# A change to a kernel

A Trainium2 kernel in raw Bass. Each change is traced through the code before it is run; then its result is given, and at the end why.

## The inputs

From the reference program:

~~~python
D_MODEL = 1024
BATCH = 1
SEQ = 256
DEPTH = 2
HEAD_DIM = 64
ROPE_THETA = 10000.0
Q_BLOCK = 128
LN_EPS = 1e-5
A_HEADS = 4
A_KV_RANK = 128
A_IDX_HEADS = 4
A_IDX_DIM = 64
A_TOPK_MAX = 256
B_HEADS = 4
B_BLOCK = 256
B_TOPK_BLOCKS = 3
C_HEADS = 8
C_KV_HEADS = 2
C_WINDOW = 128
N_BRANCH = 3
A_W = A_HEADS * HEAD_DIM
B_W = B_HEADS * HEAD_DIM
C_W = C_HEADS * HEAD_DIM
MIX_W = A_W + B_W + C_W
IN_SIZES = (A_W, A_KV_RANK, A_IDX_HEADS * A_IDX_DIM, A_IDX_DIM, A_IDX_HEADS,
            B_W, B_W, B_W,
            C_W, C_KV_HEADS * HEAD_DIM, C_KV_HEADS * HEAD_DIM,
            N_BRANCH * D_MODEL)
N_IN = sum(IN_SIZES)
N_EXPERTS = 16
N_GROUPS = 4
EXPERTS_PER_GROUP = N_EXPERTS // N_GROUPS
TOP_K = 2
D_EXPERT = 512
DN_ALPHA = (2 * DEPTH) ** 0.25
DN_BETA = (8 * DEPTH) ** -0.25
CHUNK = 64
N_BRANCHES = 3
BRANCH_WIDTH = 512
SB_HEADS = 8
SB_HEAD_DIM = BRANCH_WIDTH // SB_HEADS
CONV_CHANNELS = BRANCH_WIDTH
CONV_WIDTH = 31
GLA_HEADS = 4
GLA_GATE_RANK = 16
def setup_inputs(seed=0):
    out = dict(first_inputs(seed))
    for name, value in second_inputs(seed + 1).items():
        if name != "x":
            out[name + "_2"] = value
    return out
def setup_inputs(seed=0):
    import zlib
    import numpy as np
    out = dict(_drawn_inputs(seed))
    spreads = {}
    factors = {'c_sinks': 4.986, 'conv_ln_b_2': 4.765, 'gla_b_alpha_2': 8.0}
    for name, (base, spread) in spreads.items():
        noise = np.random.default_rng([zlib.crc32(name.encode()), seed]).standard_normal(out[name].shape)
        drawn = base * np.exp(spread * noise) if base else spread * noise
        out[name] = __import__('jax').numpy.asarray(drawn.astype(out[name].dtype))
    for name, factor in factors.items():
        out[name] = (out[name] * factor).astype(out[name].dtype)
    return out
~~~

## The kernel

This version passes the check below. Parts that the changes do not touch are left out, as marked.

~~~python
from contextlib import ExitStack
import concourse.bass as bass
from concourse import mybir
F32 = mybir.dt.float32
F32R = mybir.dt.float32r
I32 = mybir.dt.int32
ALU = mybir.AluOpType
ACT = mybir.ActivationFunctionType
AX = mybir.AxisListType
P = 128
DM = 1024
TT = 2
DEPTH = 2
DH = 64
# ... lines 15 to 21 left out
RING = 3
UNIT = 2048
HALF = UNIT // 2
AHEAD = 5
# ... lines 26 to 40 left out
FB = DFF // 256
# ... lines 42 to 56 left out
    def value(self, scale=1, more=0):
        v = self.const * scale + more
        for reg, step in self.terms:
            v = reg * (step * scale) + v
        return v
# ... lines 62 to 64 left out
    def slot(self, n):
        return self.const % n
# ... lines 67 to 99 left out
    for i, (grp, tt) in enumerate(groups):
        here = dict(grp=grp, tt=tt, n=i)
        last = i == len(groups) - 1
# ... lines 103 to 121 left out
PLAN1, T_AFTER_MIX1 = plan_mixer1()
# ... lines 123 to 143 left out
    t, g, s, steps, fills, done = 4, 2, 0, [], {("proj", 0): 0}, 0
# ... lines 145 to 257 left out
    earlier = np.where(k < q, 0.0, NEG)
# ... lines 259 to 263 left out
    parts = {
        "ident": np.eye(P),
        "mask_causal": np.concatenate([zero, causal], axis=1),
        "mask_window": np.concatenate([band, causal], axis=1),
        "mask_earlier": np.concatenate([zero, earlier], axis=1),
        "rope": np.concatenate([rope[0], rope[1]], axis=1),
# ... lines 270 to 282 left out
def build(nc, d, const_at, stacks=2):
    d_const, out = d["shape_constants"], d["out_0_dram"]
    n_const = d_const.shape[1]
    with ExitStack() as ctx:
        def sb(name, shape, dt=F32, scope=ctx):
            return scope.enter_context(nc.sbuf_tensor(name, shape, dt))
        def sem(name):
            return ctx.enter_context(nc.semaphore(name))
        g_bank = [ctx.enter_context(nc.psum_tensor(f"g_bank{i}", [P, 512], F32)) for i in range(4)]
# ... lines 292 to 295 left out
        w_hi = sb("w_hi", [P, RING, UNIT], F32R)
        w_lo = sb("w_lo", [P, RING, UNIT], F32R)
# ... lines 298 to 300 left out
        gains = sb("gains", [P, 2, DM])
# ... lines 302 to 306 left out
        mean_sq = sb("mean_sq", [P, TT, 2])
# ... lines 308 to 372 left out
        ffn_y = sb("ffn_y", [P, TT, DM], scope=ffn)
        ffn_junk = sb("ffn_junk", [P, DM], scope=ffn)
        ffn_silu = sb("ffn_silu", [P, TT, 256], scope=ffn)
        ffn_hid = sb("ffn_hid", [P, TT, 256], scope=ffn)
        ffn_t_hi = sb("ffn_t_hi", [P, 2, 2, TT * P], F32R, scope=ffn)
        ffn_t_lo = sb("ffn_t_lo", [P, 2, 2, TT * P], F32R, scope=ffn)
        w_end_hi = sb("w_end_hi", [P, UNIT], F32R, scope=ffn)
        w_end_lo = sb("w_end_lo", [P, UNIT], F32R, scope=ffn)
# ... lines 381 to 399 left out
        mix_y = gate2[:, :, 2 * DM:3 * DM]
        mix_junk = proj[:, 1, 3 * DM:4 * DM]
# ... lines 402 to 429 left out
        hi_ready, lo_ready, w_used = sem("hi_ready"), sem("lo_ready"), sem("w_used")
        g_free = [sem(f"g_free{i}") for i in range(4)]
# ... lines 432 to 439 left out
        gate_ready, merged_ready, var_ready, rstd_ready, out_ready, row_out = (
            sem(n) for n in ("gate_ready", "merged_ready", "var_ready", "rstd_ready", "out_ready", "row_out"))
# ... lines 442 to 463 left out
        tile_up_ready, tile_silu_ready, tile_hid_ready, tile_t_ready = (
            sem(n) for n in ("tile_up_ready", "tile_silu_ready", "tile_hid_ready", "tile_t_ready"))
# ... lines 466 to 470 left out
        def unit_is_used(eng, u):
            eng.wait_ge(w_used, u.value(2, 2 * RING + 2))
        def half_is_split(u, h):
            nc.tensor.wait_ge(lo_ready, u.value(2, 2 * RING + 1 + h))
        def split_hi(u, h, skipped=0):
            place = u + h // 2
            nc.scalar.wait_ge(w_used, u.value(2, 1 + h - 2 * RING * skipped))
            nc.scalar.wait_ge(landed[half_slot(u, h)], place.turn(RING).value(32, 32))
            nc.scalar.activation(half_of(w_hi, u, h), half_of(w_raw, u, h), ACT.Copy).then_inc(hi_ready, 1)
        def split_lo(u, h):
            nc.vector.wait_ge(hi_ready, u.value(2, 1 + h))
            nc.vector.tensor_tensor(half_of(w_lo, u, h), half_of(w_raw, u, h), half_of(w_hi, u, h).bitcast(F32),
                                    ALU.subtract).then_inc(lo_ready, 1)
        ASIDE, END = (w_aside_hi, w_aside_lo), (w_end_hi, w_end_lo)
# ... lines 485 to 494 left out
            def ahead(u, k=0):
                split(u, 2 * k + AHEAD)
                split(u, 2 * k + AHEAD + 1)
            return ahead
        def mm3(dst, a_hi, a_lo, b_hi, b_lo, first, last):
            nc.tensor.matmul(dst, a_hi, b_hi, start=first, stop=False)
            nc.tensor.matmul(dst, a_hi, b_lo, start=False, stop=False)
            return nc.tensor.matmul(dst, a_lo, b_hi, start=False, stop=last)
        def g_wait(f):
            nc.tensor.wait_ge(g_free[f.slot(4)], f.turn(4).value(1, 1))
            return g_bank[f.slot(4)]
# ... lines 506 to 552 left out
        def norm_first(src, dst, tt, gain, gains_at, times=1):
# ... lines 554 to 561 left out
            for kq in range(2):
                cols = slice(kq * 512, (kq + 1) * 512)
# ... lines 564 to 566 left out
        def norm_second(dst, tt, norm, bias, halves=range(2)):
# ... lines 568 to 570 left out
            for kq in halves:
                cols = slice(kq * 512, (kq + 1) * 512)
# ... lines 573 to 596 left out
        def ffn_fills(f):
            return [[f + (4 + 2 * tt + nb) for nb in range(2)] for tt in range(TT)]
        s_tiles = [s_bank[:, tt * 512:(tt + 1) * 512] for tt in range(TT)]
        def first_tiles(f):
# ... lines 601 to 606 stand in the diff
            at = layer1(l, rho)
            return dict(u=at["u"] + U_LAYER, g=at["g"] + G_LAYER, t=at["t"] + T_LAYER, s=at["s"] + S_LAYER)
        def group_steps(part):
            if part == "start":
# ... lines 611 to 650 left out
        def _(sp):
            sp.dma_start(const[:, 0:P], d_const[:, 0:P]).then_inc(const_in, 16)
            sp.dma_start(x[:, 0, :], d["x"][:, 0:P, :].rearrange("a p n -> p (a n)")).then_inc(x_in, 16)
            def load(u, src, n=512, k=4):
                s = u.slot(RING)
                dst = w_raw[:, s, :].rearrange("p (k n) -> p k n", k=k)[:, :, 0:n]
# ... lines 657 to 718 left out
                    def down(u, w, j):
                        src = d[f"{w}_w_down_2"][bass.ds(l, 1), bass.ds(j * 256, 256), :]
                        load(u, src.rearrange("a (k p) n -> p (a k) n", p=P), DM, 2)
# ... lines 722 to 832 left out
        def _(act):
# ... lines 834 to 878 left out
            for l in range(DEPTH):
# ... lines 880 to 926 left out
                for st in PLAN1:
# ... lines 928 to 932 left out
                    elif kind == "gate":
# ... lines 934 to 936 left out
                        if half and h:
                            unit_is_used(act, u + k)
                            for tt in range(TT):
                                b = (f + (12 + 2 * n + tt)).slot(4)
                                act.activation(gate[:, tt, n * 512:(n + 1) * 512], g_bank[b][:, :], ACT.Tanh, scale=0.5).then_inc(g_free[b], 1)
# ... lines 942 to 950 left out
                    elif kind == "exp":
# ... lines 952 to 955 left out
                        for h in range(4):
                            act.activation(pr[:, h, :], sc[:, h, :], ACT.Exp, bias=neg_max[:, i % 2, h:h + 1],
                                           accum_out=row_sum[:, i % 2, h:h + 1])
# ... lines 959 to 968 left out
                for k in range(4):
                    ahead(u + 22, k)
                    if k == 2:
# ... lines 972 to 989 stand in the diff
                    rnd = done + r
# ... lines 991 to 1002 left out
            for l in range(DEPTH):
                first, mixer, second = layer2(l, done)
                def in_root(i, n, junk):
                    act.wait_ge(x_ready, 3 * l + (2 * DEPTH + 1 + i))
                    for tt in range(TT):
                        act.activation(junk, x[:, tt, :], ACT.Square, scale=DM ** -0.5, accum_out=mean_sq[:, tt, 0:1])
                        act.drain()
                    act.sem_inc(square_ready, 1)
                    act.wait_ge(var_ready, At(8 + n, (l, 11)).value(1, 1))
                    act.activation(rstd_in[:, :], rstd_in[:, :], ACT.Sqrt)
# ... lines 1013 to 1023 stand in the diff
                def feed_forward(at, i, n, w, t_next):
                    u, f, t = at["u"], at["g"], at["t"]
                    in_root(i, n, ffn_junk[:, :])
                    def silu_tile(tt, bank):
                        act.activation(ffn_silu[:, tt, :], bank[:, 0:256], ACT.Silu, scale=rstd_in[:, tt:tt + 1])
# ... lines 1029 to 1058 left out
                    d9, d10, end = u + (U_FFN - 2), u + (U_FFN - 1), u + U_FFN
                    t10, fills = t + (2 + 2 * FB), ffn_fills(f)
# ... lines 1061 to 1068 left out
                    for h in range(2):
                        split_hi_to(END, d10, h)
# ... lines 1071 to 1073 left out
                    act.drain().then_inc(tile_silu_ready, 1)
                    hid_tile(t10, 0, 1)
# ... lines 1076 to 1083 stand in the diff
                    silu_tile(1, s_tiles[1])
                    act.drain().then_inc(up_silu_ready, 1)
                    hid_tile(t10 + 1, 1, 1)
                    split_hi(end, 2)
                    act.activation(root_of[:, :], c("ones", 0, 1), ACT.Sqrt)
# ... lines 1089 to 1096 stand in the diff
                    split_hi(end, 4)
                feed_forward(first, 0, 0, 0, mixer["t"])
                u, f, t = mixer["u"], mixer["g"], mixer["t"]
                in_root(1, 3, mix_junk)
                def proj_out(i, fill):
                    blk = PROJ2_ORDER[i]
                    unit_is_used(act, u + UNITS2.index(("proj", i, 1)))
                    for tt in range(TT):
                        b = (f + (fill + tt)).slot(4)
                        act.activation(proj[:, tt, blk * 512:(blk + 1) * 512], g_bank[b][:, :],
                                       {4: ACT.Sigmoid, 7: ACT.Silu}.get(blk, ACT.Copy),
                                       scale=rstd_in[:, tt:tt + 1]).then_inc(g_free[b], 1)
# ... lines 1109 to 1118 left out
                for st in PLAN2:
# ... lines 1120 to 1124 left out
                    elif kind == "lr_out":
                        unit_is_used(act, u + UNITS2.index(("lr", 0, 0)))
                        b = (f + st["fill"]).slot(4)
                        act.activation(lr_t[:, :], g_bank[b][0:16, 0:TT * P], ACT.Copy).then_inc(g_free[b], 1)
                        act.drain().then_inc(lr_t_ready, 1)
                        act.sem_inc(g_free[(f + (st["fill"] + 1)).slot(4)], 1)
# ... lines 1131 to 1152 left out
                    elif kind == "gate_out":
# ... lines 1154 to 1157 left out
                        for tt in range(TT):
                            b = (f + (st["fill"] + tt)).slot(4)
                            act.activation(gate2[:, tt, n * 512:(n + 1) * 512], g_bank[b][:, :], ACT.Tanh,
                                           scale=rstd_half[:, tt:tt + 1]).then_inc(g_free[b], 1)
# ... lines 1162 to 1200 left out
                    elif kind == "gla_q":
                        tf = t + st["t"]
                        act.wait_ge(t_ready, tf.value(1, 1))
                        for v in range(2):
                            act.activation(lin_qt[:, v, :, :], t_bank[tf.slot(2)][:, :].rearrange("p (h n) -> p h n", h=2), ACT.Copy,
                                           scale=c("chunk_of", v, v + 1))
# ... lines 1207 to 1222 left out
                    elif kind == "gla_out":
# ... lines 1224 to 1233 left out
                        for tt in range(TT):
                            for h in range(4):
                                act.activation(gla_o[:, tt, h * P:(h + 1) * P], gla_o[:, tt, h * P:(h + 1) * P], ACT.Copy,
                                               scale=mean_sq8[:, tt, h:h + 1])
# ... lines 1238 to 1247 left out
                split_hi(u + 37, 0)
                ahead(u + 35)
                act_xt(t + (T_AFTER_MIX2 + 4), 2, MERGED[1])
                end, fills = u + 39, mix_fills(f)
                split_hi(u + 38, 1)
# ... lines 1253 to 1266 stand in the diff
                feed_forward(second, 2, 8, 1, None if l == DEPTH - 1 else layer2(l + 1, done)[0]["t"])
        @block.tensor
        def _(pe):
            pe.sem_inc(w_used, 2 * RING)
# ... lines 1271 to 1282 left out
            def idle_products(bank, n):
                for _ in range(n):
                    pe.transpose(bank[:, 0:P], ident, ident)
            def x_quads(t, rows_before, tt, idle=0):
                for kq in range(2):
                    if kq == 0:
                        idle_products(t_wait(t + 2 * tt), idle)
                    pe.wait_ge(row_ready, rows_before + (2 * tt + kq + 1))
                    bank = t_wait(t + (2 * tt + kq))
                    for j in range(4):
                        last = pe.transpose(bank[:, j * P:(j + 1) * P], x[:, tt, (4 * kq + j) * P:(4 * kq + j + 1) * P], ident)
                    last.then_inc(t_ready, 1)
            for l in range(DEPTH):
# ... lines 1296 to 1298 left out
                if l == 0:
                    idle_products(t_wait(t), 10)
# ... lines 1301 to 1304 left out
                for tt in range(TT):
                    bank = g_wait(f + tt)
                    if tt == 0:
                        idle_products(bank, 8 if l else 24)
                    for half in range(2):
                        uu = u + half
# ... lines 1311 to 1421 left out
                def merged_quads(blk):
                    pe.wait_ge(merged_ready, 2 * l + (blk + 1))
                    for tt in range(TT):
                        bank = t_wait(t + (T_AFTER_MIX1 + 2 * blk + tt))
# ... lines 1426 to 1428 left out
                def out_unit(half, blk, tts):
                    uu = u + (26 + 2 * half + blk)
                    s = uu.slot(RING)
                    for h in range(2):
                        half_is_split(uu, h)
                        for tt in tts:
                            ff = f + (36 + 2 * blk + tt)
                            bank = g_bank[ff.slot(4)] if half or h else g_wait(ff)
                            for k in (2 * h, 2 * h + 1):
                                kk = 4 * half + k
                                last = mm3(bank[:, :], xt_hi[:, kk, tt * P:(tt + 1) * P], xt_lo[:, kk, tt * P:(tt + 1) * P],
                                           w_hi[:, s, k * 512:(k + 1) * 512], w_lo[:, s, k * 512:(k + 1) * 512], kk == 0, kk == 7)
                        if TT - 1 in tts:
                            last.then_inc(w_used, 1)
                    return last
                for blk in range(2):
                    for half in range(2):
                        uu = u + (22 + 2 * blk + half)
                        s = uu.slot(RING)
                        for h in range(2):
                            half_is_split(uu, h)
                            br, first, stop = ((h, True, True), (2, h == 0, h == 1))[half]
                            for tt in range(TT):
                                ff = f + (24 + 6 * blk + 2 * br + tt)
                                bank = g_wait(ff) if first else g_bank[ff.slot(4)]
                                for k in (2 * h, 2 * h + 1):
                                    kk = 8 * half + k
                                    last = mm3(bank[:, :], xt_hi[:, kk, tt * P:(tt + 1) * P], xt_lo[:, kk, tt * P:(tt + 1) * P],
                                               w_hi[:, s, k * 512:(k + 1) * 512], w_lo[:, s, k * 512:(k + 1) * 512],
                                               first and k == 2 * h, stop and k == 2 * h + 1)
                            last.then_inc(w_used, 1)
                        if blk == 1 and half == 0:
                            merged_quads(0)
# ... lines 1462 to 1481 stand in the diff
                    part = slice(tt * P, (tt + 1) * P)
                    for k in range(8):
                        last = mm3(s_bank[0:NE, part], wr_hi[:, k, :], wr_lo[:, k, :], xt_hi[:, k, part], xt_lo[:, k, part], k == 0, k == 7)
                last.then_inc(s_ready, 1)
                pe.wait_ge(router_t_ready, l + 1)
                bank = t_wait(t + (T_AFTER_MIX1 + 8))
# ... lines 1488 to 1491 left out
                idle_products(g_wait(spare), 16)
                pe.wait_ge(in_grp_ready, l + 1)
                bank = t_wait(t + (T_AFTER_MIX1 + 9))
# ... lines 1495 to 1497 left out
                idle_products(g_wait(spare), 18)
                R = rounds_loop(pe, 1, l + 1)
                with pe.Fori(0, R) as r:
                    at_r = in_round(l, done + r)
                    rnd = done + r
                    def run(part, g):
                        count = plus(At(0, (rnd, 16)), 0, g, 4)
                        for what, e, half, place in walk(part, at_r, g):
                            if what == "gather":
                                src = g if part == "start" else g + 1
                                pe.wait_ge(first_onehot_ready if part == "start" else onehot_ready, done + l + (r + 1))
# ... lines 1509 to 1541 left out
                            else:
# ... lines 1543 to 1549 left out
                                for h in range(2):
                                    half_is_split(place, h)
                                    if what == "down":
                                        for nb in range(2):
                                            kk, c0 = 2 * half + h, h * DM + nb * 512
# ... lines 1555 to 1566 left out
                    for groups in (range(NG - 1), (NG - 1,)):
                        pe.wait_ge(y_ready, 4 * rnd + (groups[-1] + 1))
                        for i in range(4):
                            tt, nb = i // 2, i % 2
# ... lines 1571 to 1581 left out
            for l in range(DEPTH):
# ... lines 1583 to 1590 left out
                def first_units(u, src, t, i, n_xt, bank_of):
                    if l == 0 and i == 0:
                        idle_products(t_wait(t), 64)
                    if l + i == 0:
                        xt_quads(src, t, i, 0)
                    for tt in range(TT):
                        bank = bank_of(tt)
                        for half in range(2):
                            uu = u + half
                            s = uu.slot(RING)
                            pe.wait_ge(xt_ready, XT_ALL2 * l + (2 * 10 + n_xt + 2 * tt + half + 1))
                            for h in range(2):
# ... lines 1603 to 1607 left out
                                if tt == TT - 1:
                                    last.then_inc(w_used, 1)
                                elif half == 1 and h == 0:
                                    xt_quads(src, t, i, 1)
                def feed_forward(at, i, w, n_xt, nxt):
                    u, f, t, s0 = at["u"], at["g"], at["t"], at["s"]
                    q0 = At(w * FB, (l, 2 * FB))
                    def gate_up(uj, sj, halves=(0, 1), tts=range(TT), homes=(None, None)):
                        if halves[0] == 0 and tts[0] == 0:
                            s_wait(sj)
                        for half in halves:
                            uu = uj + half
                            s = uu.slot(RING)
                            hi, lo = (a[:, :] for a in homes[half]) if homes[half] else (w_hi[:, s, :], w_lo[:, s, :])
                            for h in range(2):
                                half_is_split(uu, h)
                                for tt in tts:
                                    for k in (2 * h, 2 * h + 1):
                                        kk = 4 * half + k
                                        last = mm3(s_bank[:, tt * 512:(tt + 1) * 512], xt_hi[:, kk, tt * P:(tt + 1) * P],
                                                   xt_lo[:, kk, tt * P:(tt + 1) * P], hi[:, k * 512:(k + 1) * 512],
                                                   lo[:, k * 512:(k + 1) * 512], kk == 0, kk == 7)
                                if tts[-1] == TT - 1:
                                    last.then_inc(w_used, 1)
# ... lines 1632 to 1655 stand in the diff
                        else:
                            pe.wait_ge(tile_hid_ready, 2 * l + (w + 1))
# ... lines 1658 to 1662 left out
                    first_units(u, ffn_y, t, i, n_xt, lambda tt: g_wait(f + tt)[:, :])
# ... lines 1664 to 1673 left out
                    d9, d10, q9, q10 = u + (U_FFN - 2), u + (U_FFN - 1), q0 + (FB - 2), q0 + (FB - 1)
                    for tt in range(TT):
# ... lines 1676 to 1678 left out
                        down(d9, q9, False, False, ((tt, 0),))
                        hid_t(t + (2 + 2 * FB), q10, (tt,))
# ... lines 1681 to 1689 stand in the diff
                    return qk_t[64 * half:64 * half + 64, blk, a:a + n]
                def branch_quads(j, tj):
# ... lines 1692 to 1697 left out
                first_units(u, mix_y, t, 1, 4, lambda tt: g_wait(f + tt)[:, :])
                for st in PLAN2:
# ... lines 1700 to 1702 left out
                    elif kind == "unit":
                        uu = u + st["k"]
                        s = uu.slot(RING)
                        for h in range(2):
                            half_is_split(uu, h)
                            bank = g_bank[(f + st["fill"]).slot(4)] if h else g_wait(f + st["fill"])
# ... lines 1709 to 1711 left out
                            last.then_inc(w_used, 1)
# ... lines 1713 to 1829 left out
                for blk in range(2):
                    for j, br in enumerate(BRANCH2_ORDER):
                        uu = u + (29 + 3 * blk + j)
                        s = uu.slot(RING)
                        pe.wait_ge(xt_ready, XT_ALL2 * l + (2 * 10 + 9 + j))
                        for h in range(2):
                            half_is_split(uu, h)
                            for tt in range(TT):
                                ff = f + (32 + 6 * blk + 2 * j + tt)
                                bank = g_bank[ff.slot(4)] if h else g_wait(ff)
# ... lines 1840 to 1843 left out
                            last.then_inc(w_used, 1)
# ... lines 1845 to 1849 left out
                def out_unit(half, blk, tts):
                    uu = u + (35 + 2 * half + blk)
                    s = uu.slot(RING)
                    hi, lo = (a[:, :] for a in ASIDE) if (half, blk) == (0, 1) else (w_hi[:, s, :], w_lo[:, s, :])
                    for h in range(2):
                        half_is_split(uu, h)
                        for tt in tts:
                            ff = f + (44 + 2 * blk + tt)
                            bank = g_bank[ff.slot(4)] if half or h else g_wait(ff)
                            for k in (2 * h, 2 * h + 1):
                                kk = 4 * half + k
                                last = mm3(bank[:, :], xt_hi[:, kk, tt * P:(tt + 1) * P], xt_lo[:, kk, tt * P:(tt + 1) * P],
                                           hi[:, k * 512:(k + 1) * 512], lo[:, k * 512:(k + 1) * 512], kk == 0, kk == 7)
                        if TT - 1 in tts:
                            last.then_inc(w_used, 1)
                    return last
                pe.wait_ge(xt_ready, XT_ALL2 * l + (2 * 10 + 12))
                out_unit(0, 0, (0, 1))
# ... lines 1868 to 1874 stand in the diff
                xt_quads(ffn_y, second["t"], 2, 0)
                out_unit(1, 1, (1,))
                feed_forward(second, 2, 1, 13, None if l == DEPTH - 1 else (ffn_y, layer2(l + 1, done)[0]["t"], 0, 0, l + 1))
        @block.vector
        def _(dve):
# ... lines 1880 to 1889 left out
            def rope(src, lo, heads):
                dst = rot[:, :, lo:lo + heads * DH].rearrange("p t (h d) -> p t h d", d=DH)
# ... lines 1892 to 1916 left out
            def norm_in(dst, layer, i, tt, kq, gain=gains[:, 0, :]):
# ... lines 1918 to 1920 left out
                cols = slice(kq * 512, (kq + 1) * 512)
                dve.tensor_tensor(dst[:, tt, cols], x[:, tt, cols], gain[:, cols], ALU.mult).then_inc(normed_ready, 1)
            rho = dve.alloc_register("rounds_done_dve")
            dve.reg_mov(rho, 0)
            for l in range(DEPTH):
# ... lines 1926 to 2045 left out
                for blk in range(2):
                    for half in range(2):
# ... lines 2048 to 2050 left out
                        for br in ((0, 1) if half == 0 else (2,)):
                            for tt in range(TT):
# ... lines 2053 to 2056 left out
                                dve.scalar_tensor_tensor(out=m_ if br == 0 else gated[:, tt, :], in0=g_, scalar=1.0, in1=g_bank[b][:, :],
                                                         op0=ALU.add, op1=ALU.mult).then_inc(g_free[b], 1)
# ... lines 2059 to 2061 left out
                        if blk == 1 and half == 0:
                            dve_xt(t + T_AFTER_MIX1, At(8, (l, 16)), 2, MERGED[0])
# ... lines 2064 to 2071 stand in the diff
                            dve.wait_ge(wo_ready, 2 * l + (blk + 1))
                        else:
                            unit_is_used(dve, u + (28 + blk))
                        b = (f + (36 + 2 * blk + tt)).slot(4)
                        xs = x[:, tt, blk * 512:(blk + 1) * 512]
                        dve.scalar_tensor_tensor(out=xs, in0=xs, scalar=2 * ALPHA, in1=g_bank[b][:, :], op0=ALU.mult,
                                                 op1=ALU.add).then_inc(g_free[b], 1)
                        row_stats(x, tt, blk)
                        if tt and blk == 0:
# ... lines 2081 to 2089 stand in the diff
                aff_t = t_bank[tf.slot(2)][:, 0:TT * NE].rearrange("p (a b) -> p a b", a=TT)
                dve.tensor_tensor(sel[:, :, :], aff_t, b_router[:, :].unsqueeze(1).to_broadcast([P, TT, NE]), ALU.add)
# ... lines 2092 to 2121 left out
                def make_onehot():
# ... lines 2123 to 2126 left out
                        if g == 0:
                            dve.drain().then_inc(first_onehot_ready, 1)
# ... lines 2129 to 2135 stand in the diff
                    dve.tensor_scalar(grp_score[:, :, :], in_grp[:, :, :], 1.0, -NEG, ALU.subtract, ALU.mult)
                    dve.drain()
# ... lines 2138 to 2154 left out
                with dve.Fori(0, R) as r:
                    at_r = in_round(l, done + r)
                    rnd = done + r
                    def run(part, g):
                        count, held = plus(At(0, (rnd, 16)), 0, g, 4), []
                        for what, e, half, place in walk(part, at_r, g):
                            if last_down(part, what, e):
                                held.append(place)
                            elif half is not None:
                                ahead(place)
                                if what == "up" and half == 1:
# ... lines 2166 to 2168 left out
                                    dve.scalar_tensor_tensor(out=hid[:, e % 2, :], in0=g_bank[b][:, :],
                                                             scalar=comb_slot[:, bass.ds(g * EPG + e, 1)], in1=silu_g[:, e % 2, :],
                                                             op0=ALU.mult, op1=ALU.mult).then_inc(g_free[b], 1)
# ... lines 2172 to 2200 left out
                    for i in range(4):
                        tt, nb = i // 2, i % 2
# ... lines 2203 to 2205 left out
                        dve.tensor_tensor(a_, a_, g_bank[b][:, :], ALU.add).then_inc(g_free[b], 1)
# ... lines 2207 to 2231 left out
            for l in range(DEPTH):
                first, mixer, second = layer2(l, done)
                def in_root(n, sq):
                    dve.wait_ge(square_ready, 15 * l + (sq + 1))
                    dve.tensor_scalar(rstd_in[:, :], mean_sq[:, :, 0:1].rearrange("p a b -> p (a b)"), RMS_EPS, None, ALU.add)
                    dve.drain()
                    dve.reciprocal(rstd_in[:, :], rstd_in[:, :]).then_inc(var_ready, 1)
                    dve.wait_ge(rstd_ready, At(8 + n, (l, 11)).value(1, 1))
                    fence(dve)
                def row_returned(tt, n, sq, dst, fills, factor, times, nxt):
                    def scaled(nb):
                        cols = slice(nb * 512, (nb + 1) * 512)
                        b = fills[tt][nb].slot(4)
# ... lines 2245 to 2259 stand in the diff
                        if nxt is None:
                            dve.drain().then_inc(row_out, 1)
                        else:
                            dst_next, layer, i_next, t_next, n_xt = nxt
                            norm_in(dst_next, layer, i_next, tt, nb)
                    if tt == TT - 1:
                        dve.drain().then_inc(x_ready, 1)
# ... lines 2267 to 2269 left out
                def feed_forward(at, n, sq, i, w, nxt):
# ... lines 2271 to 2276 left out
                    def hid_tile(tf, q, tt, b):
                        dve.wait_ge(ffn_hi_ready, q.value(2, tt + 1))
                        part = slice(tt * P, (tt + 1) * P)
                        dve.tensor_tensor(ffn_t_lo[:, b, :, part], t_bank[tf.slot(2)][:, 0:256].rearrange("p (a b) -> p a b", a=2),
                                          ffn_t_hi[:, b, :, part].bitcast(F32), ALU.subtract).then_inc(t_free[tf.slot(2)], 1)
# ... lines 2282 to 2288 left out
                    def hid_t(tj, q):
                        for tt in range(TT):
                            hid_tile(tj + tt, q, tt, 0)
                        dve.drain().then_inc(ffn_t_ready, 1)
# ... lines 2293 to 2295 left out
                    for fill in range(4):
                        dve.sem_inc(g_free[(f + fill).slot(4)], 1)
# ... lines 2298 to 2310 left out
                    d9, d10, end = u + (U_FFN - 2), u + (U_FFN - 1), u + U_FFN
                    t10, q10, fills = t + (2 + 2 * FB), q0 + (FB - 1), ffn_fills(f)
# ... lines 2313 to 2325 left out
                    hid_tile(t10, q10, 0, 1)
                    dve.drain().then_inc(tile_t_ready, 1)
                    for h in range(2):
                        split_lo(end, h)
                    dve.wait_ge(post_in, 48 * l + (16 * i + 16))
                    row_returned(0, n + 1, sq + 1, ffn_y, fills, 0.5, 1, nxt)
                    dve.wait_ge(up_silu_ready, q10.value(1, 1))
                    hidden_tile(1, s_tiles[1])
                    dve.drain().then_inc(ffn_hid_ready, 1)
                    dve.sem_inc(s_free, 1)
                    hid_tile(t10 + 1, q10, 1, 1)
                    dve.drain().then_inc(ffn_t_ready, 1)
                    split_lo(end, 2)
                    if nxt is not None:
                        next_xt(0, nxt)
                    split_lo(end, 3)
                    row_returned(1, n + 1, sq + 1, ffn_y, fills, 0.5, 1, nxt)
                    if nxt is not None:
                        next_xt(1, nxt)
                    split_lo(end, 4)
                feed_forward(first, 0, 0, 0, 0, (mix_y, l, 1, mixer["t"], 4))
# ... lines 2347 to 2486 left out
                for pad in (30, 31):
                    dve.sem_inc(g_free[(f + pad).slot(4)], 1)
                for blk in range(2):
                    for j, br in enumerate(BRANCH2_ORDER):
# ... lines 2491 to 2501 left out
                        for tt in range(TT):
# ... lines 2503 to 2507 left out
                            dve.scalar_tensor_tensor(out=m_ if j == 0 else tmp, in0=g_, scalar=1.0, in1=g_bank[b][:, :],
                                                     op0=ALU.add, op1=ALU.mult).then_inc(g_free[b], 1)
# ... lines 2510 to 2517 left out
                end, fills, nxt = u + 39, mix_fills(f), (ffn_y, l, 2, second["t"], 20)
                split_lo(u + 38, 1)
                for h in range(2):
                    split_lo(end, h)
                dve.wait_ge(post_in, 48 * l + 32)
                row_returned(0, 6, 6, mix_y, fills, 1.0, 2, nxt)
                split_lo(end, 2)
                next_xt(0, nxt)
                split_lo(end, 3)
                row_returned(1, 6, 6, mix_y, fills, 1.0, 2, nxt)
                next_xt(1, nxt)
                split_lo(end, 4)
                feed_forward(second, 8, 10, 2, 1, None if l == DEPTH - 1 else (ffn_y, l + 1, 0, layer2(l + 1, done)[0]["t"], 0))
def kernel(**inputs):
# ... lines 2532 to 2546 left out
~~~

## The check

Each version is built for the chip and then run in the instruction-level simulator with its race detector on. The run must end, and the outputs must be finite and agree with the reference within bounds. A version can fail by a data race, a semaphore race, a deadlock, NaN or inf, wrong values, a read of memory that it has not written, or a refusal by the build. The simulator fills memory that was never written with NaN and refuses most reads of bytes that still belong to an earlier tile.

## Change 1, to the kernel above

~~~diff
--- before.py
+++ after.py
@@ -601,6 +601,8 @@
             return [g_bank[(f + tt).slot(4)] for tt in range(TT)]
         def mix_fills(f):
             return [[f + (44 + 2 * nb + tt) for nb in range(2)] for tt in range(TT)]
+        def out_at(l, i):
+            return 8 * l + (0, 3, 5)[i]
         def fence(eng):
             eng.sem_inc(fences[eng.engine], 1)
         def in_round(l, rho):
@@ -972,18 +974,20 @@
                         act_xt(t + T_AFTER_MIX1, 2, MERGED[0])
                 ahead(u + 26)
                 act_xt(t + (T_AFTER_MIX1 + 2), 2, MERGED[1])
-                ahead(u + 27)
-                split_hi(u + 28, AHEAD)
+                split_hi(u + 29, 1)
                 for tt in range(TT):
                     tile_root(tt, At(tt, (l, 4)))
+                    if tt == 0:
+                        split_hi(u + 30, 0)
                     act_xt(t + (T_AFTER_MIX1 + 4 + 2 * tt), 2, TILE[tt])
                 act.preload_act_table_set("sigmoid_and_others")
-                for h in range(2, 4):
+                for h in range(1, 3):
                     split_hi(u + 30, h)
                 act.wait_ge(s_ready, (at["s"] + (S_LAYER - 1)).value(1, 1))
                 act.activation(router_t[:, :], s_bank[0:NE, 0:TT * P], ACT.Sigmoid).then_inc(s_free, 1)
                 act.drain().then_inc(router_t_ready, 1)
-                split_hi(u + 30, 4)
+                for h in range(3, 5):
+                    split_hi(u + 30, h)
                 R = rounds_loop(act, 1, l + 1)
                 with act.Fori(0, R) as r:
                     at_r = in_round(l, done + r)
@@ -1013,11 +1017,10 @@
                     act.drain().then_inc(rstd_ready, 1)
                     act.activation(rstd_half[:, :], rstd_in[:, :], ACT.Copy, scale=0.5)
                     act.drain()
-                def squares(tt, fills, junk, factor):
-                    for nb in range(2):
-                        act.activation(junk[:, nb * 512:(nb + 1) * 512], g_bank[fills[tt][nb].slot(4)][:, :], ACT.Square,
-                                       scale=DM ** -0.5 / factor, accum_out=mean_sq[:, tt, nb:nb + 1])
-                        act.drain().then_inc(square_ready, 1)
+                def square(tt, nb, fills, junk, factor):
+                    act.activation(junk[:, nb * 512:(nb + 1) * 512], g_bank[fills[tt][nb].slot(4)][:, :], ACT.Square,
+                                   scale=DM ** -0.5 / factor, accum_out=mean_sq[:, tt, nb:nb + 1])
+                    act.drain().then_inc(square_ready, 1)
                 def root(tt, n):
                     act.wait_ge(var_ready, At(8 + n + tt, (l, 11)).value(1, 1))
                     act.activation(rstd[:, tt:tt + 1], rstd[:, tt:tt + 1], ACT.Sqrt).then_inc(rstd_ready, 1)
@@ -1076,8 +1079,9 @@
                     split_hi(end, 0, 1)
                     act.activation(root_of[:, :], c("ones", 0, 1), ACT.Sqrt)
                     split_hi(end, 1, 1)
-                    act.wait_ge(out_ready, 3 * l + (i + 1))
-                    squares(0, fills, ffn_junk[:, :], 0.5)
+                    for nb in range(2):
+                        act.wait_ge(out_ready, out_at(l, i) + nb + 1)
+                        square(0, nb, fills, ffn_junk[:, :], 0.5)
                     root(0, n + 1)
                     act.preload_act_table_set("silu_and_others")
                     unit_is_used(act, u + (U_FFN - 3))
@@ -1089,8 +1093,10 @@
                     if t_next is not None:
                         act_xt(t_next, 2, [(0, 0), (0, 1)])
                     split_hi(end, 3)
+                    act.wait_ge(out_ready, out_at(l, i) + 3)
+                    square(1, 0, fills, ffn_junk[:, :], 0.5)
                     unit_is_used(act, d10)
-                    squares(1, fills, ffn_junk[:, :], 0.5)
+                    square(1, 1, fills, ffn_junk[:, :], 0.5)
                     root(1, n + 1)
                     if t_next is not None:
                         act_xt(t_next + 2, 2, [(1, 0), (1, 1)])
@@ -1253,14 +1259,16 @@
                 for h in range(2):
                     split_hi(end, h, 1)
                 act.activation(root_of[:, :], c("ones", 0, 1), ACT.Sqrt)
-                act.wait_ge(out_ready, 3 * l + 2)
-                squares(0, fills, mix_junk, 1.0)
+                for nb in range(2):
+                    act.wait_ge(out_ready, out_at(l, 1) + nb + 1)
+                    square(0, nb, fills, mix_junk, 1.0)
                 root(0, 6)
                 split_hi(end, 2)
                 act_xt(second["t"], 2, [(0, 0), (0, 1)])
                 split_hi(end, 3)
-                unit_is_used(act, u + 38)
-                squares(1, fills, mix_junk, 1.0)
+                for nb in range(2):
+                    unit_is_used(act, u + (37 + nb))
+                    square(1, nb, fills, mix_junk, 1.0)
                 root(1, 6)
                 act_xt(second["t"] + 2, 2, [(1, 0), (1, 1)])
                 split_hi(end, 4)
@@ -1462,20 +1470,21 @@
                 pe.wait_ge(xt_ready, 10 * l + 7)
                 out_unit(0, 0, (0, 1))
                 merged_quads(1)
-                out_unit(0, 1, (0, 1))
+                out_unit(0, 1, (0,))
                 pe.wait_ge(xt_ready, 10 * l + 8)
                 out_unit(1, 0, (0,)).then_inc(wo_ready, 1)
                 out_unit(1, 1, (0,)).then_inc(wo_ready, 1)
+                out_unit(0, 1, (1,))
                 out_unit(1, 0, (1,))
+                x_quads(t + (T_AFTER_MIX1 + 4), 8 * l + 4, 0)
                 out_unit(1, 1, (1,))
                 pe.wait_ge(router_split, 2)
                 spare = in_round(l, done)["g"]
                 for tt in range(TT):
                     if tt:
                         idle_products(g_wait(spare), 20)
-                    x_quads(t + (T_AFTER_MIX1 + 4), 8 * l + 4, tt)
-                    if tt:
-                        idle_products(g_wait(spare), 11)
+                        x_quads(t + (T_AFTER_MIX1 + 4), 8 * l + 4, tt)
+                        idle_products(g_wait(spare), 5)
                     pe.wait_ge(xt_ready, 10 * l + (9 + tt))
                     if tt == 0:
                         s_wait(at["s"] + (S_LAYER - 1))
@@ -1632,24 +1641,35 @@
                         if halves[-1] == 1 and tts[-1] == TT - 1:
                             pe.sem_inc(s_ready, 1)
                         return last
-                    def down(uu, q, first_, last_, parts=((0, 0), (1, 0), (0, 1), (1, 1)), b=0):
+                    def down(uu, q, first_, last_, parts=((0, 0), (1, 0), (0, 1), (1, 1))):
                         s = uu.slot(RING)
-                        hi, lo = (a[:, :] for a in END) if b else (w_hi[:, s, :], w_lo[:, s, :])
-                        if b == 0 or parts[0][0]:
-                            pe.wait_ge(ffn_t_ready, q.value(1, 1))
-                        else:
-                            pe.wait_ge(tile_t_ready, 2 * l + (w + 1))
+                        pe.wait_ge(ffn_t_ready, q.value(1, 1))
                         for tt, k in parts:
                             half_is_split(uu, k)
                             for nb in range(2):
                                 fi = f + (4 + 2 * tt + nb)
                                 bank = g_wait(fi) if first_ and k == 0 else g_bank[fi.slot(4)]
                                 c0 = k * DM + nb * 512
-                                last = mm3(bank[:, :], ffn_t_hi[:, b, k, tt * P:(tt + 1) * P], ffn_t_lo[:, b, k, tt * P:(tt + 1) * P],
-                                           hi[:, c0:c0 + 512], lo[:, c0:c0 + 512], first_ and k == 0, last_ and k == 1)
+                                last = mm3(bank[:, :], ffn_t_hi[:, 0, k, tt * P:(tt + 1) * P], ffn_t_lo[:, 0, k, tt * P:(tt + 1) * P],
+                                           w_hi[:, s, c0:c0 + 512], w_lo[:, s, c0:c0 + 512], first_ and k == 0, last_ and k == 1)
                             if tt == TT - 1:
                                 last.then_inc(w_used, 1)
-                        return last
+                    def down_end(tt):
+                        if tt == 0:
+                            pe.wait_ge(tile_t_ready, 2 * l + (w + 1))
+                        else:
+                            pe.wait_ge(ffn_t_ready, q10.value(1, 1))
+                        part = slice(tt * P, (tt + 1) * P)
+                        for nb in range(2):
+                            for k in range(2):
+                                half_is_split(d10, k)
+                                c0 = k * DM + nb * 512
+                                last = mm3(g_bank[(f + (4 + 2 * tt + nb)).slot(4)][:, :], ffn_t_hi[:, 1, k, part], ffn_t_lo[:, 1, k, part],
+                                           w_end_hi[:, c0:c0 + 512], w_end_lo[:, c0:c0 + 512], False, k == 1)
+                            if tt and nb:
+                                last.then_inc(w_used, 2)
+                            else:
+                                last.then_inc(out_ready, 1)
                     def hid_t(tj, q, tts=range(TT)):
                         if tts[-1] == TT - 1:
                             pe.wait_ge(ffn_hid_ready, q.value(1, 2))
@@ -1681,9 +1701,7 @@
                         down(d9, q9, False, False, ((tt, 1),))
                         if tt and nxt is not None:
                             xt_quads(*nxt)
-                        last = down(d10, q10, False, True, ((tt, 0), (tt, 1)), 1)
-                        if tt == 0:
-                            last.then_inc(out_ready, 1)
+                        down_end(tt)
                 feed_forward(first, 0, 0, 0, (mix_y, mixer["t"], 1, 0))
                 u, f, t = mixer["u"], mixer["g"], mixer["t"]
                 def head2(blk, half, a, n):
@@ -1868,7 +1886,7 @@
                 merged_quads(1)
                 out_unit(0, 1, (0,))
                 pe.wait_ge(xt_ready, XT_ALL2 * l + (2 * 10 + 13))
-                out_unit(1, 0, (0,))
+                out_unit(1, 0, (0,)).then_inc(out_ready, 1)
                 out_unit(1, 1, (0,)).then_inc(out_ready, 1)
                 out_unit(0, 1, (1,))
                 out_unit(1, 0, (1,))
@@ -2064,8 +2082,7 @@
                     dve.drain().then_inc(merged_ready, 1)
                 ahead(u + 26)
                 dve_xt(t + (T_AFTER_MIX1 + 2), At(10, (l, 16)), 2, MERGED[1])
-                ahead(u + 27)
-                split_lo(u + 28, AHEAD)
+                split_lo(u + 29, 1)
                 for tt in range(TT):
                     for blk in range(2):
                         if tt == 0:
@@ -2081,9 +2098,11 @@
                             dve_xt(t + (T_AFTER_MIX1 + 4), At(12, (l, 16)), 2, TILE[0])
                     norm_first(x, x, tt, gains[:, 0, :], 64 * l + 32, times=2)
                     norm_second(x, tt, At(tt, (l, 4)), gains[:, 1, :])
+                    if tt == 0:
+                        split_lo(u + 30, 0)
                 dve.drain().then_inc(x_ready, 1)
                 dve_xt(t + (T_AFTER_MIX1 + 6), At(14, (l, 16)), 2, TILE[1])
-                for h in range(2, 4):
+                for h in range(1, 3):
                     split_lo(u + 30, h)
                 tf = t + (T_AFTER_MIX1 + 8)
                 dve.wait_ge(t_ready, tf.value(1, 1))
@@ -2129,7 +2148,8 @@
                     dve.drain().then_inc(onehot_ready, 1)
                     dve.tensor_scalar(place[:, :, :], place[:, :, :], float(-P), None, ALU.add)
                 make_onehot()
-                split_lo(u + 30, 4)
+                for h in range(3, 5):
+                    split_lo(u + 30, h)
                 def combination():
                     aff_b = b_router[:, :].unsqueeze(1).to_broadcast([P, TT, NE])
                     dve.tensor_tensor(sel[:, :, :], aff[:, :, :], aff_b, ALU.add)
@@ -2245,15 +2265,17 @@
                         dve.tensor_tensor(dst[:, tt, cols], g_bank[b][:, :], gains[:, 1, cols], ALU.mult).then_inc(g_free[b], 1)
                     dve.wait_ge(square_ready, 15 * l + (sq + 2 * tt + 1))
                     scaled(0)
+                    dve.drain()
                     dve.wait_ge(square_ready, 15 * l + (sq + 2 * tt + 2))
                     dve.scalar_tensor_tensor(out=rstd[:, tt:tt + 1], in0=mean_sq[:, tt, 0:1], scalar=RMS_EPS * (times / factor) ** 2,
                                              in1=mean_sq[:, tt, 1:2], op0=ALU.add, op1=ALU.add)
                     dve.drain()
                     dve.reciprocal(rstd[:, tt:tt + 1], rstd[:, tt:tt + 1]).then_inc(var_ready, 1)
-                    scaled(1)
-                    dve.drain()
                     dve.wait_ge(rstd_ready, At(8 + n + tt, (l, 11)).value(1, 1))
                     for nb in range(2):
+                        if nb:
+                            scaled(1)
+                            dve.drain()
                         cols = slice(nb * 512, (nb + 1) * 512)
                         dve.scalar_tensor_tensor(out=x[:, tt, cols], in0=dst[:, tt, cols], scalar=rstd[:, tt:tt + 1], in1=x[:, tt, cols],
                                                  op0=ALU.mult, op1=ALU.add)
~~~

### Trace

1. Hunks in order.
- H1: adds `out_at(l, i) = 8*l + (0,3,5)[i]`.
- H2, ACT stack 1: `ahead(u+27)` and `split_hi(u+28, AHEAD)` replaced; w_used, hi_ready.
- H3: `squares` becomes `square` per nb; square_ready.
- H4, H5: ACT feed_forward waits on out_ready per bank.
- H6: ACT mixer waits on out_ready and w_used per bank.
- H7: PE stack-1 out_unit order; x_quads tile 0 moved up; idle count.
- H8, H9: `down` loses `b`; new `down_end`; out_ready, w_used, END buffers.
- H10: a second out_ready increment in the mixer.
- H11 to H13: DVE split_lo order mirrors H2.
- H14: `scaled(1)` moved after the rstd_ready wait; g_free.

2. Split sequence. `split(u, h)` has index `u.value(2, 1+h)`, so write n = 2k+h for unit u+k. `ahead(u+26)` covers h=5,6: n=57,58. Old: `ahead(u+27)` 59,60; `split_hi(u+28,5)` 61; (u+30, 2..3) 62,63; (u+30,4) 64. New: (u+29,1) 59; (u+30,0) 60; (u+30,1..2) 61,62; (u+30,3..4) 63,64. The same six halves are split in the same order on ACT and on DVE, so hi_ready and lo_ready totals hold.

3. w_used. PE starts with 2*RING = 6. `split_hi` n waits w_used ≥ 2u+1+n (skipped=0). Using half m brings the count to 2u+6+m+1, so split n needs half n-6 used, the same ring half-slot three units back. Units: out_unit(0,0)=26 (m=52,53), (0,1)=27 (54,55), (1,0)=28 (56,57), (1,1)=29 (58,59). Increments fire only when `TT - 1 in tts`. New PE order: (0,0,(0,1)) gives 52,53; then (0,1,(1,)) gives 54,55; (1,0,(1,)) 56,57; (1,1,(1,)) 58,59. The order of the counts remains monotone in the unit.

4. Does the ring hold units 26 to 29 now that unit 27 is released late? Unit 29 shares slot with unit 26. Split 58 needs m=52 and split 59 needs m=53, both given by out_unit(0,0,(0,1)). So out_unit(1,1,(0,)), which waits lo_ready for 58 and 59, can run before unit 27 is released. Split 60 (unit 30, into the slot of 27) needs m=54, from out_unit(0,1,(1,)), which follows out_unit(1,1,(0,)) and needs only unit 27 and its bank. No ASIDE buffer is needed in stack 1.

5. Deadlock trace, stack 1. ACT: split 59, tile_root(0), split_hi 60, act_xt tile 0. tile_root(0) depends on DVE row_stats after wo_ready, from out_unit(1,0,(0,)) and (1,1,(0,)); DVE has done split_lo 59 before that loop. PE then runs (0,1,(1,)), (1,0,(1,)), then x_quads tile 0, which waits row_ready ≥ 8l+4+1 and +2 from DVE norm_second(tt=0). That needs tile_root(0) and tile-0 banks. DVE: norm_second(0), split_lo 60 (hi from ACT, which needs m=54, already given), then tt=1 blk 0 `unit_is_used(u+28)` needs w_used ≥ 2(u+28)+8, i.e. m=57, given before x_quads. Then `dve_xt` tile 0, which needs x_quads and act_xt, both free. Then blk 1 waits m=59 from out_unit(1,1,(1,)), issued after x_quads tile 0. `t_wait(t+T_AFTER_MIX1+4)` needs earlier merged xt fills, done before. Splits 61,62 need m=55,56; 63,64 need 57,58. The chain has no cycle. The bodies of tile_root, act_xt and dve_xt are left out.

6. Banks in stack 1. Fills f+36+2blk+tt: 36,37 (blk 0), 38,39 (blk 1), four distinct slots. out_unit(0,1,(1,)) makes `g_wait(f+39)` at half 0, h 0 and `kk == 0` starts its group. Bank 38 starts in (0,1,(0,)) and ends in (1,1,(0,)); bank 39 ends in (1,1,(1,)). Each group begins with its start flag. xt for half 0, tile 1 is read later than before: could act_xt of TILE[0] overwrite it? That write follows x_quads tile 0's t_ready, which comes after out_unit(0,1,(1,)) and (1,0,(1,)); the Trainium skill page "PSUM — Partial Sum Buffer" states matmuls start and complete in program order. out_unit(1,1,(1,)) now runs beside the TILE[0] writes, but reads columns `tt*P:(tt+1)*P` with tt=1. TILE's definition is left out; the stack-2 call `act_xt(second["t"], 2, [(0,0),(0,1)])` overlaps its own `out_unit(1,1,(1,))` with (tile, quad) pairs, which matches tile-0 columns only. x tile 0 is read by PE after row_ready; DVE's tt=1 writes touch x[:,1].

7. out_ready per layer. Feed-forward: `down_end(0)` increments twice, `down_end(1)` once (nb=0): 3. Mixer: 2. Second feed-forward: 3. Total 8, offsets 0,3,5, matching out_at. l=0: ACT waits 1,2,3; 4,5; 6,7,8. l=1: 9,10,11; 12,13; 14,15,16. Each value is reached by one specific matmul on PE.

8. down_end. Bank `f+4+2tt+nb` equals `ffn_fills[tt][nb]`. With nb outer, bank nb gets k=0,1 with stop at k=1, then the increment on the last matmul. ACT squares bank nb=0 while PE writes bank nb=1: different tensors, different banks. Old d10 gave w_used +1 at (1,0) and +1 at (1,1); new gives +2 at the end, so `unit_is_used(act, d10)` is still reached and now covers bank (1,1). Who waits on the intermediate value 2·d10+7, which is now skipped? With end = d10+1, `split_hi(end,h)` waits 2·d10+3+h: h=3 waits +6 (d9 used), h=4 waits +7, and comes after `unit_is_used(act, d10)` at +8 on the same queue. That wait is already met, so it is unambiguous. `split_hi(end,3)` precedes the new out_ready wait and needs nothing from d10. `q10`, `d10` are bound before `down_end` is called. half_is_split(d10,k) is kept for both k.

9. Mixer, stack 2. fills[tt][nb] = f+44+2nb+tt. out_unit(1,0,(0,)) ends bank 44 = fills[0][0], (1,1,(0,)) ends 46 = fills[0][1]. For tile 1, unit 35+2+0 = u+37 ends bank 45, u+38 ends bank 47. `unit_is_used(u+37)` needs the count of unit 37; increments come in order 35, 36 (out_unit(0,1,(1,))), 37, 38. Correct pairing.

10. row_returned. `scaled(0)` reads bank nb=0 after square_ready sq+2tt+1, raised by ACT's drain after its read, so ACT and DVE do not share that bank; ACT is on bank nb=1 meanwhile. square_ready still rises twice per tile. The added `dve.drain()` after scaled(0) orders dst's write before its read at nb=0; `scaled(1)` has its own drain before the nb=1 read, and sits after the wait for +2. dst can be dst_next (ffn_y to ffn_y): norm_in at nb=0 writes columns 0:512, scaled(1) writes 512:1024, disjoint. In the mixer, mix_y and ffn_y belong to different scopes; normed writes to the next buffer at nb=0 now precede scaled(1), which reads only PSUM and gains[:,1] and writes dst, after writes of dst columns 0:512 already sat there. Whether the two buffers overlap in SBUF is left out. g_free for bank nb=1 rises later, after rstd_ready, which ACT's root gives after var_ready with no PE wait between.

11. Weighing. Counts of hi_ready, lo_ready, w_used, out_ready and square_ready agree, no cycle appears, and each PSUM read follows its last matmul. The riskiest new access is x_quads tile 0 and its xt writes running beside out_unit(1,1,(1,)), closed by `pe.wait_ge(row_ready, ...)` and the tile-1 column slice; next is the +2 jump on w_used, closed by `unit_is_used(act, d10)` ahead of `split_hi(end, 4)`. The forecast is a pass.

Verdict before the run: it passes the check (chance of passing: 77 in 100).

### Result

The version passed the check. It also gave the right result on a Trainium2 chip.

## Why change 1 passed

A near version failed with a data race:

~~~text
PsumBankConflict: PSUM bank conflict (core 0): Activation READ(g_bank1) and the earlier DVE READ(g_bank1) both use PSUM bank 1, partitions 0-31, and nothing orders them: the earlier instruction is DVE instruction #1315 and engine Activation is only synchronized with DVE instructions through #1311.
Prior Instruction I-23045 : DVE TensorTensor wait:S[out_ready]>=2 out=[dt.float32@ffn_y_set+512:[[2048, 128], [1, 512]]] in=[dt.float32@g_bank1_set:[[512, 128], [1, 512]], dt.float32@gains_set+1536:[[2048, 128], [1, 512]]] op=AluOpType.mult 
[cut]
~~~

From that version to this one (the hunks that bear on the fault; 3 others are left out):

~~~diff
--- before.py
+++ after.py
@@ -2259,23 +2259,22 @@
                     dve.wait_ge(rstd_ready, At(8 + n, (l, 11)).value(1, 1))
                     fence(dve)
-                def row_returned(tt, i, u_last, n, sq, dst, fills, factor, times, nxt):
+                def row_returned(tt, n, sq, dst, fills, factor, times, nxt):
                     def scaled(nb):
                         cols = slice(nb * 512, (nb + 1) * 512)
-                        return dve.tensor_tensor(dst[:, tt, cols], g_bank[fills[tt][nb].slot(4)][:, :], gains[:, 1, cols], ALU.mult)
+                        b = fills[tt][nb].slot(4)
+                        dve.tensor_tensor(dst[:, tt, cols], g_bank[b][:, :], gains[:, 1, cols], ALU.mult).then_inc(g_free[b], 1)
                     dve.wait_ge(square_ready, 15 * l + (sq + 2 * tt + 1))
-                    scaled(0).then_inc(g_free[fills[tt][0].slot(4)], 1)
-                    if tt == 0:
-                        dve.wait_ge(out_ready, out_at(l, i) + 2)
-                    else:
-                        unit_is_used(dve, u_last)
-                    scaled(1)
+                    scaled(0)
+                    dve.drain()
                     dve.wait_ge(square_ready, 15 * l + (sq + 2 * tt + 2))
                     dve.scalar_tensor_tensor(out=rstd[:, tt:tt + 1], in0=mean_sq[:, tt, 0:1], scalar=RMS_EPS * (times / factor) ** 2,
                                              in1=mean_sq[:, tt, 1:2], op0=ALU.add, op1=ALU.add)
-                    dve.drain().then_inc(g_free[fills[tt][1].slot(4)], 1)
+                    dve.drain()
                     dve.reciprocal(rstd[:, tt:tt + 1], rstd[:, tt:tt + 1]).then_inc(var_ready, 1)
-                    dve.drain()
                     dve.wait_ge(rstd_ready, At(8 + n + tt, (l, 11)).value(1, 1))
                     for nb in range(2):
+                        if nb:
+                            scaled(1)
+                            dve.drain()
                         cols = slice(nb * 512, (nb + 1) * 512)
                         dve.scalar_tensor_tensor(out=x[:, tt, cols], in0=dst[:, tt, cols], scalar=rstd[:, tt:tt + 1], in1=x[:, tt, cols],
~~~

The weakest place is the second PSUM bank of each returned row, `fills[tt][1]`. Two engines read it: ACT in `square(tt, 1, ...)` and DVE in `scaled(1)`. The Trainium skill page "PSUM — Partial Sum Buffer" states that two engines on one bank and quadrant at once collide, and a read against a read counts. So it is not enough that both wait for the producing matmul.

In the near version, `scaled(1)` for tile 0 waited only on `dve.wait_ge(out_ready, out_at(l, i) + 2)`. ACT waits for the same value at nb=1 before its `square`. The message shows this: the DVE TensorTensor I-23045 carries `wait:S[out_ready]>=2` (l=0, i=0: 0+2), reads `g_bank1` and writes `ffn_y` from element 512. The ACT read is not printed; it is likely `square(0, 1, ...)`. The message and the page agree.

In this version, `scaled(1)` stands after `dve.wait_ge(square_ready, 15 * l + (sq + 2 * tt + 2))`. ACT raises that count with `act.drain().then_inc(square_ready, 1)` after its read of the bank. The passing kernel was protected by the same wait. `scaled(0)` follows the wait for +1, while ACT reads the other bank.

The trace in hindsight. Step 10 decided it: `scaled(1)` "sits after the wait for +2", though the step gave that only a clause, in a sentence about drains. Step 11 ranked `x_quads` and the `w_used` jump as riskiest and never named the shared ACT/DVE read of bank nb=1, where the near version broke. Steps 5, 6 and 10 rested on left-out lines: `tile_root`, `act_xt` and `dve_xt`, `TILE`, and the `mix_y`/`ffn_y` overlap. The run found no deadlock or race there.

To carry over. When ACT and DVE both read a matmul's PSUM bank and a change moves one of the reads or splits its signals per bank, check that the second reader waits on the first reader's completion. Waiting only on the matmul's semaphore lets the two reads collide.
